# A change to a kernel

A Trainium2 kernel in Tile. Each change is traced through the code before it is run; then its result is given, and at the end why.

## The inputs

From the reference program:

~~~python
D_MODEL = 1024
BATCH = 1
SEQ = 512
DEPTH = 1
ROPE_THETA = 500000.0
NORM_EPS = 1e-6
BLOCK_Q = 128
MLA_HEADS = 8
MLA_NOPE_DIM = 64
MLA_ROPE_DIM = 32
MLA_QK_DIM = MLA_NOPE_DIM + MLA_ROPE_DIM
MLA_V_DIM = 64
MLA_Q_RANK = 384
MLA_KV_RANK = 256
MLA_WIDTH = MLA_HEADS * MLA_V_DIM
DIFF_HEADS = 4
DIFF_HEAD_DIM = 64
DIFF_V_DIM = 2 * DIFF_HEAD_DIM
DIFF_ROT_DIM = DIFF_HEAD_DIM // 4
DIFF_QK_WIDTH = DIFF_HEADS * 2 * DIFF_HEAD_DIM
DIFF_WIDTH = DIFF_HEADS * DIFF_V_DIM
N_BRANCHES = 2
IN_SIZES = (MLA_Q_RANK, MLA_KV_RANK, MLA_ROPE_DIM, DIFF_QK_WIDTH, DIFF_QK_WIDTH, DIFF_WIDTH, N_BRANCHES * D_MODEL)
IN_WIDTH = MLA_Q_RANK + MLA_KV_RANK + MLA_ROPE_DIM + 2 * DIFF_QK_WIDTH + DIFF_WIDTH + N_BRANCHES * D_MODEL
FFN_HIDDEN = ((-(-8 * D_MODEL // 3) + 255) // 256) * 256
kernel_name = "hybrid_mla_diffattn_gated_block"
_drawn_inputs = setup_inputs
def setup_inputs(seed: int = 0) -> dict:
    key = jax.random.key(seed)
    ks = jax.random.split(key, 24)
    def dense(k, fan_in, fan_out):
        return jax.random.normal(k, (DEPTH, fan_in, fan_out), jnp.float32) * fan_in ** -0.5
    def gain(k, n):
        return 1.0 + 0.02 * jax.random.normal(k, (DEPTH, n), jnp.float32)
    def small(k, n, s):
        return s * jax.random.normal(k, (DEPTH, n), jnp.float32)
    x = jax.random.normal(ks[0], (BATCH, SEQ, D_MODEL), jnp.float32)
    positions = jnp.broadcast_to(jnp.arange(SEQ, dtype=jnp.int32)[None, :], (BATCH, SEQ))
    return {
        "x": x,
        "positions": positions,
        "norm_mix_g": gain(ks[1], D_MODEL),
        "w_in": dense(ks[2], D_MODEL, IN_WIDTH),
        "b_gate": small(ks[3], N_BRANCHES * D_MODEL, 0.1),
        "mla_q_norm_g": gain(ks[4], MLA_Q_RANK),
        "mla_w_uq": dense(ks[5], MLA_Q_RANK, MLA_HEADS * MLA_QK_DIM),
        "mla_kv_norm_g": gain(ks[6], MLA_KV_RANK),
        "mla_w_ukv": dense(ks[7], MLA_KV_RANK, MLA_HEADS * (MLA_NOPE_DIM + MLA_V_DIM)),
        "diff_lambda_q1": small(ks[8], DIFF_HEAD_DIM, 0.1),
        "diff_lambda_k1": small(ks[9], DIFF_HEAD_DIM, 0.1),
        "diff_lambda_q2": small(ks[10], DIFF_HEAD_DIM, 0.1),
        "diff_lambda_k2": small(ks[11], DIFF_HEAD_DIM, 0.1),
        "diff_subln_g": gain(ks[12], DIFF_V_DIM),
        "w_branch_mla": dense(ks[13], MLA_WIDTH, D_MODEL),
        "w_branch_diff": dense(ks[14], DIFF_WIDTH, D_MODEL),
        "w_out": dense(ks[15], D_MODEL, D_MODEL),
        "norm_ffn_g": gain(ks[16], D_MODEL),
        "w_ffn_gate": dense(ks[17], D_MODEL, FFN_HIDDEN),
        "w_ffn_up": dense(ks[18], D_MODEL, FFN_HIDDEN),
        "w_ffn_down": dense(ks[19], FFN_HIDDEN, D_MODEL),
        "norm_final_g": 1.0 + 0.02 * jax.random.normal(ks[20], (D_MODEL,), jnp.float32),
    }
def setup_inputs(seed=0):
    import zlib
    import numpy as np
    out = dict(_drawn_inputs(seed))
    spreads = {}
    factors = {'norm_mix_g': 3.187,
     'b_gate': 3.348,
     'mla_q_norm_g': 8.0,
     'mla_kv_norm_g': 8.0,
     'diff_lambda_k1': 8.0,
     'diff_lambda_q2': 8.0,
     'diff_subln_g': 75.877,
     'norm_ffn_g': 13.108,
     'norm_final_g': 25.828}
    for name, (base, spread) in spreads.items():
        noise = np.random.default_rng([zlib.crc32(name.encode()), seed]).standard_normal(out[name].shape)
        drawn = base * np.exp(spread * noise) if base else spread * noise
        out[name] = __import__('jax').numpy.asarray(drawn.astype(out[name].dtype))
    for name, factor in factors.items():
        out[name] = (out[name] * factor).astype(out[name].dtype)
    return out
~~~

## The kernel

This version passes the check below.

~~~python
import math
from contextlib import ExitStack
import numpy as np
import concourse.bacc as bacc
import concourse.bass as bass
import concourse.tile as tile
from concourse import mybir
from concourse.bass_utils import run_bass_kernel_spmd
from concourse.masks import make_causal_mask, make_identity
F32 = mybir.dt.float32
F32R = mybir.dt.float32r
BF16 = mybir.dt.bfloat16
I32 = mybir.dt.int32
AF = mybir.ActivationFunctionType
ALU = mybir.AluOpType
AX = mybir.AxisListType
PSUM = bass.MemoryType.PSUM
P = 128
S = 512
D = 1024
KD = D // P
NB = S // P
EPS = 1e-6
THETA = 500000.0
HID = 2816
NF = HID // P
LAMBDA_INIT = 0.8 - 0.6 * math.exp(-0.3 * 0)
QR, KVR, RD = 384, 256, 32
C_KV, C_DQ, C_DK, C_DV, C_G = 384, 672, 1184, 1696, 2208
MLA_SCALE = 96.0 ** -0.5
DIFF_SCALE = 64.0 ** -0.5
OFF = (0, 512, 896, 1152)
MAGIC = 12582912.0
TWO_PI = 6.283185
BUFS = dict(X=2, L=23, P=6, PT=1, raw=3, w=3, t=5, sm=24)
LOADS = "r x0 A0 i A2 x1 A4 A6 x2 x3 B0 B2 B4 B6".split()
START = "r t0 d6 a0 a1 a2 a3 t1 s0 s1 a4 a5 a6 a7 t23 s2 s3 b0 b1 b2 b3 b4 b5 b6 b7".split()
TAB_T = 2
NORM_LATE = True
W_POOL = "a0 a1 a4 b0 b1 b2 b3 b4 b5 b6 b7".split()
W_DVE = "b0 b1 b2 b3 b4 b5 b6 b7".split()
TR2 = 'sc'
ROT_DVE = True
N_WARM = 8
P_POOL = (0, 1)
P_DVE = ()
ROPE_DVE = False
W_ENG0 = ['act', 'pool']
W_ENG = ['dve', 'pool']
FILL = [[("gate", 0, 0)], [], [("pe", 0), ("mr", 0), ("gate", 0, 1), ("mv", 0)]]
FILL_MLA = [[("mqk", 1), ("mr", 1), ("v", 0), ("pe", 1)],
            [("mqk", 2), ("mr", 2), ("v", 1), ("mv", 1)],
            [("mqk", 3), ("mr", 3), ("qk", 0)],
            [("qk", 1)]]
FILL_DIFF = [[("qk", 2), ("gate", 0, 2)],
             [("qk", 3), ("gate", 0, 3), ("gate", 0, 4)],
             [("gate", 0, 5), ("gate", 0, 6), ("gate", 0, 7)],
             [("gate", 1, m) for m in range(KD)]]
FILL_END = []
PBUFS = dict(mm=3, sc=2, tr=2, pv=1)
def _inv_2pi_pieces():
    from fractions import Fraction
    v = Fraction(1) / (2 * Fraction("3.14159265358979323846264338327950288419716939937510582"))
    out = []
    for bits in (14, 26, 38, 50, 62):
        q = Fraction(round(v * 2 ** bits), 2 ** bits)
        out.append(float(q))
        v -= q
    return out
def _constants():
    f = np.float32(-math.log(THETA)) * np.arange(16, dtype=np.float32) * np.float32(2.0 / RD)
    inv = np.exp(f.astype(np.float32)).astype(np.float32)
    cst = np.zeros((P, 4, P), np.float32)
    col = np.zeros((P, 2), np.float32)
    for q in range(4):
        col[32 * q:32 * q + 16, 0] = inv
        for r in range(P):
            d = r % 64
            if d < 16:
                cst[32 * q + 2 * (d % 8), 0, r] = 1.0
                cst[32 * q + 2 * (d % 8), 1, r] = -1.0 if d < 8 else 1.0
            d = r % 32
            cst[32 * q + d % 16, 2, r] = 1.0
            cst[32 * q + d % 16, 3, r] = -1.0 if d < 16 else 1.0
    for r in range(P):
        col[r, 1] = 0.0 if r % 64 < 16 else 1.0
    return np.concatenate([cst.reshape(P, 4 * P), col], axis=1)
def build(ctx, nc, tc, a, out):
    sb = ctx.enter_context(tc.tile_pool(name="sb", bufs=1))
    pp = ctx.enter_context(tc.tile_pool(name="pp", bufs=2, space=PSUM))
    uid = [0]
    def nm(s):
        uid[0] += 1
        return f"{s}_{uid[0]}"
    def T(tag, shape, dtype):
        return sb.tile(shape, dtype, name=nm(tag), tag=tag, bufs=BUFS[tag])
    def PS(tag):
        return pp.tile([P, 512], F32, name=nm("ps_" + tag), tag=tag, bufs=PBUFS[tag])
    def L_():
        return T("L", [P, 2, S], F32R)
    def LF():
        return T("L", [P, 1024], F32)
    def tmp():
        return T("t", [P, S], F32)
    def sm(w=1):
        return T("sm", [P, w], F32)
    def r32(ap):
        return ap.bitcast(F32)
    def dma(o, i):
        nc.sync.dma_start(out=o, in_=i)
    tc.cur_priority = 1000000
    ahead = [1000]
    class urgent:
        def __enter__(self):
            self.saved = tc.cur_priority
            tc.cur_priority = ahead[0]
        def __exit__(self, *e):
            ahead[0] = tc.cur_priority
            tc.cur_priority = self.saved
    def kview(name, c0, n, k0=0, kn=None):
        w = a[name][0]
        kn = kn or (w.shape[0] // P - k0)
        return w[k0 * P:(k0 + kn) * P, c0:c0 + n].rearrange("(k p) n -> p k n", p=P)
    LOG_EXP = "natural_log_exp_and_others"
    table = [nc.scalar.preload_act_table_set(LOG_EXP)]
    def load_log_exp(after):
        with tc.issue_after(after.ins):
            table[0] = nc.scalar.preload_act_table_set(LOG_EXP)
    def log_exp(**kw):
        with tc.issue_after(table[0].ins):
            return nc.scalar.activation(**kw)
    warm = T("P", [P, S], BF16)
    nc.vector.memset(warm, 0.0)
    warm_ps = PS("pv")
    def dummies(n):
        for _ in range(n):
            nc.tensor.matmul(out=warm_ps, lhsT=warm[:, :P], rhs=warm, start=True, stop=True)
    xts = [LF() for _ in range(NB)]
    ones = sb.tile([P, P], F32, name="ones")
    nc.vector.memset(ones, 1.0)
    def load_x(t):
        for c in range(2):
            dma(xts[t][:, c * S:(c + 1) * S], a["x"][0, t * P:(t + 1) * P, c * S:(c + 1) * S])
    misc = T("PT", [P, 2560], F32)
    lat_raw = [T("w", [P, 2, 1024], F32R) for _ in range(3)]
    def latent_load(b, k):
        c0, n = ((0, QR), (C_KV, KVR + RD))[b]
        if b == 1 and k == 6:
            v = misc[:, 11 * P:11 * P + 2 * n]
        else:
            i = k % 4 if b == 0 else k
            v = r32(lat_raw[k // 4 if b == 0 else 2]).rearrange("p a b -> p (a b)")[:, i * n:(i + 2) * n]
        v = v.rearrange("p (a b) -> p a b", a=2)
        dma(v, kview("w_in", c0, n, k, 2))
        for j in range(2):
            lat_w[k + j][b] = v[:, j, :]
    lat_w = [[None, None] for _ in range(KD)]
    ccol = sb.tile([P, 2], F32, name="ccol")
    cst, lv = misc[:, 0:4 * P], misc[:, 4 * P:6 * P].rearrange("p (i d) -> p i d", i=4)
    ang, turn, pos_i, rows, ah = [misc[:, i * P:(i + 1) * P] for i in range(6, 11)]
    pos_i, rows, ah = pos_i.bitcast(I32), rows[0:30], ah.bitcast(F32R)
    cols = sb.tile([P, 30], F32, name="cols")
    R_BG, R_QG, R_KG, R_SG, R_XG = 0, 16, 19, 21, 22
    def col(r):
        return cols[:, r:r + 1]
    def small_inputs():
        dma(ccol, a["cst"][:, 4 * P:4 * P + 2])
        dma(pos_i, a["positions"])
    for step in LOADS:
        k = int(step[1:] or 0)
        if step[0] == "x":
            load_x(k)
        elif step[0] == "r":
            dma(rows, a["rows"])
        elif step[0] == "i":
            small_inputs()
        else:
            latent_load("AB".index(step[0]), k)
    def columns():
        dummies(N_WARM)
        pc = PS("sc")
        nc.tensor.transpose(out=pc[:, :30], in_=rows, identity=ident[:30, :30])
        nc.vector.tensor_copy(out=cols, in_=pc[:, :30])
        nc.vector.tensor_scalar(out=cols[:, R_SG:R_SG + 1], in0=cols[:, R_SG:R_SG + 1], scalar1=1.0 - LAMBDA_INIT,
                                scalar2=None, op0=ALU.mult)
    ident = sb.tile([P, P], F32, name="ident")
    make_identity(nc, ident)
    mask = sb.tile([P, S], BF16, name="mask")
    nc.gpsimd.memset(mask[:, :S - P], 0.0)
    make_causal_mask(nc, mask[:, S - P:], mask_val=-3.0e38)
    last_exp = [None]
    def rsqrt(ss, n, w=1):
        v, y, z = sm(w), sm(w), sm(w)
        nc.vector.tensor_scalar(out=v, in0=ss, scalar1=1.0 / n, scalar2=EPS, op0=ALU.mult, op1=ALU.add)
        log_exp(out=y, in_=v, func=AF.Ln)
        last_exp[0] = log_exp(out=y, in_=y, func=AF.Exp, scale=-0.5)
        if w == 1:
            nc.vector.tensor_scalar(out=z, in0=v, scalar1=y, scalar2=y, op0=ALU.mult, op1=ALU.mult)
        else:
            nc.vector.tensor_mul(out=z, in0=y, in1=y)
            nc.vector.tensor_mul(out=z, in0=z, in1=v)
        nc.vector.tensor_scalar(out=z, in0=z, scalar1=-0.5, scalar2=1.5, op0=ALU.mult, op1=ALU.add)
        nc.vector.tensor_mul(out=y, in0=y, in1=z)
        return y
    def split(src, hi, lo, scale=1.0):
        if isinstance(scale, float):
            nc.scalar.activation(out=hi, in_=src, func=AF.Copy, scale=scale)
        else:
            nc.scalar.activation(out=hi, in_=src, func=AF.Identity, scale=scale)
        if isinstance(scale, float) and scale == 1.0:
            nc.vector.tensor_sub(out=lo, in0=src, in1=r32(hi))
        else:
            nc.vector.scalar_tensor_tensor(out=lo, in0=src, scalar=scale, in1=r32(hi),
                                           op0=ALU.mult, op1=ALU.subtract)
    w_eng = list(W_ENG0)
    def round_hi(o, i):
        if w_eng[0] == 'act':
            nc.scalar.activation(out=o, in_=i, func=AF.Copy)
        else:
            nc.vector.tensor_copy(out=o, in_=i)
    def round_lo(o, i, hi):
        (nc.vector if w_eng[1] == 'dve' else nc.gpsimd).tensor_sub(out=o, in0=i, in1=r32(hi))
    def weights(src, n0, n1, pick=None):
        raw = T("raw", [P, 1024], F32)
        n = n0 * n1
        rv = raw[:, :n].rearrange("p (a b) -> p a b", a=n0)
        if isinstance(src, list):
            for i, s_ in enumerate(src):
                dma(rv[:, i, :].rearrange("p (h d) -> p h d", h=s_.shape[1]), s_)
        else:
            dma(rv, src)
        w = T("w", [P, 2, 1024], F32R)
        if pick is None:
            round_hi(w[:, 0, :n], raw[:, :n])
            round_lo(w[:, 1, :n], raw[:, :n], w[:, 0, :n])
        else:
            nk = sum(h * (d1 - d0) for h, d0, d1 in pick)
            wv = [w[:, s, :n0 * nk].rearrange("p (a b) -> p a b", a=n0) for s in range(2)]
            c = 0
            for h, d0, d1 in pick:
                src_ = rv.rearrange("p a (h e) -> p a h e", h=h)[:, :, :, d0:d1]
                hi, lo = [v[:, :, c:c + h * (d1 - d0)].rearrange("p a (h e) -> p a h e", h=h) for v in wv]
                c += h * (d1 - d0)
                round_hi(hi, src_)
                round_lo(lo, src_, hi)
            n = n0 * nk
        return [w[:, i, :n].rearrange("p (a b) -> p a b", a=n0) for i in range(2)]
    def mm3(o, lhs, rhs, start, stop):
        (lh, ll), (rh, rl) = lhs, rhs
        nc.tensor.matmul(out=o, lhsT=lh, rhs=rh, start=start, stop=False)
        nc.tensor.matmul(out=o, lhsT=lh, rhs=rl, start=False, stop=False)
        return nc.tensor.matmul(out=o, lhsT=ll, rhs=rh, start=False, stop=stop)
    def norm_transpose(xt, g, dst, t, junk):
        ss = sm()
        nc.scalar.activation(out=junk, in_=xt, func=AF.Square, accum_out=ss)
        rs = rsqrt(ss, D)
        nc.vector.scalar_tensor_tensor(out=junk, in0=xt, scalar=rs, in1=g, op0=ALU.mult, op1=ALU.mult)
        for h in range(2):
            pt = PS("tr")
            for k in range(4):
                nc.tensor.transpose(out=pt[:, k * P:(k + 1) * P], in_=junk[:, (4 * h + k) * P:(4 * h + k + 1) * P],
                                    identity=ident)
            split(pt.rearrange("p (k n) -> p k n", k=4), dst[h][:, :, 0, t * P:(t + 1) * P],
                  dst[h][:, :, 1, t * P:(t + 1) * P])
    def norm_tiles():
        return [T("X", [P, 4, 2, S], F32R) for _ in range(2)]
    xn = norm_tiles()
    def latent_weights(b, k):
        raw = lat_w[k][b]
        n = (QR, KVR + RD)[b]
        w = T("L", [P, 2, n], F32R)
        if "ab"[b] + str(k) in W_DVE:
            nc.vector.tensor_copy(out=w[:, 0, :], in_=raw)
        else:
            nc.scalar.activation(out=w[:, 0, :], in_=raw, func=AF.Copy)
        (nc.gpsimd if "ab"[b] + str(k) in W_POOL else nc.vector).tensor_sub(out=w[:, 1, :], in0=raw, in1=r32(w[:, 0, :]))
        lat_w[k][b] = [w[:, s, :] for s in range(2)]
    x_ss = sm(NB)
    last_t, last_hi = [None], [None]
    def scaled_transpose(t0, t1):
        n = t1 - t0
        for k0 in range(0, KD, 4 // n):
            pt = PS("tr" if k0 // (4 // n) % 2 == 0 else TR2)
            c = 0
            for k in range(k0, k0 + 4 // n):
                for t in range(t0, t1):
                    last_t[0] = nc.tensor.transpose(out=pt[:, c:c + P], in_=xts[t][:, k * P:(k + 1) * P], identity=ident)
                    c += P
            parts = [[pt[:, (k - k0) * n * P:(k - k0 + 1) * n * P]]
                     + [xn[k // 4][:, k % 4, s_, t0 * P:t1 * P] for s_ in range(2)] + [col(R_XG + k)]
                     for k in range(k0, k0 + 4 // n)]
            for src, hi, lo, g in parts:
                last_hi[0] = nc.scalar.activation(out=hi, in_=src, func=AF.Identity, scale=g)
            for src, hi, lo, g in parts:
                nc.vector.scalar_tensor_tensor(out=lo, in0=src, scalar=g, in1=r32(hi), op0=ALU.mult, op1=ALU.subtract)
    def x_square(t):
        with tc.issue_after(last_hi[0].ins):
            nc.scalar.activation(out=xts[t], in_=xts[t], func=AF.Square, accum_out=x_ss[:, t:t + 1])
    for step in START:
        k = int(step[1:2] or 0)
        if step[0] == "r":
            columns()
        elif step[0] == "d":
            with tc.issue_after(last_t[0].ins):
                dummies(int(step[1:]))
        elif step[0] in "ab":
            latent_weights("ab".index(step[0]), k)
        else:
            if step[0] == "s":
                x_square(k)
            else:
                scaled_transpose(k, int(step[-1]) + 1)
    dma(cst, a["cst"][:, 0:4 * P])
    dma(misc[:, 4 * P:6 * P], a["lambdas"].broadcast_to([P, 256]))
    def xa(k, sl=slice(None)):
        return [xn[k // 4][:, k % 4, s, sl] for s in range(2)]
    x_rs = rsqrt(x_ss, D, NB)
    x_ms = sm(NB)
    nc.vector.tensor_mul(out=x_ms, in0=x_rs, in1=x_rs)
    lp = lv[:, 0:4:2, :]
    nc.vector.tensor_mul(out=lp, in0=lv[:, 0:4:2, :], in1=lv[:, 1:4:2, :])
    ls = sm(2)
    nc.vector.tensor_reduce(out=ls, in_=lp, axis=AX.X, op=ALU.add)
    log_exp(out=ls, in_=ls, func=AF.Exp)
    neg_lam = sb.tile([P, 1], F32, name="neg_lam")
    nc.vector.tensor_sub(out=neg_lam, in0=ls[:, 1:2], in1=ls[:, 0:1])
    nc.vector.tensor_scalar(out=neg_lam, in0=neg_lam, scalar1=LAMBDA_INIT, scalar2=None, op0=ALU.subtract)
    rot = nc.vector if ROT_DVE else nc.gpsimd
    rot.tensor_copy(out=ang, in_=pos_i)
    rot.tensor_scalar(out=ang, in0=ang, scalar1=ccol[:, 0:1], scalar2=0.0, op0=ALU.mult, op1=ALU.add)
    nc.vector.tensor_copy(out=ah, in_=ang)
    ahl, acc, ry, rx = [v[:, c:c + 2 * P].rearrange("p (s n) -> p s n", s=2) for v in (tmp(), tmp()) for c in (0, 2 * P)]
    rot.tensor_copy(out=ahl[:, 0, :], in_=r32(ah))
    rot.tensor_sub(out=ahl[:, 1, :], in0=ang, in1=ahl[:, 0, :])
    for j, c in enumerate(_inv_2pi_pieces()):
        rot.tensor_scalar(out=ry, in0=ahl, scalar1=c, scalar2=MAGIC, op0=ALU.mult, op1=ALU.add)
        rot.tensor_scalar(out=ry, in0=ry, scalar1=MAGIC, scalar2=0.0, op0=ALU.subtract, op1=ALU.add)
        rot.tensor_scalar(out=rx, in0=ahl, scalar1=c, scalar2=0.0, op0=ALU.mult, op1=ALU.add)
        if j == 0:
            rot.tensor_sub(out=acc, in0=rx, in1=ry)
        else:
            rot.tensor_sub(out=rx, in0=rx, in1=ry)
            rot.tensor_add(out=acc, in0=acc, in1=rx)
    rot.tensor_add(out=turn, in0=acc[:, 0, :], in1=acc[:, 1, :])
    for _ in range(2):
        rot.tensor_scalar(out=ry[:, 0, :], in0=turn, scalar1=MAGIC, scalar2=0.0, op0=ALU.add, op1=ALU.add)
        rot.tensor_scalar(out=ry[:, 0, :], in0=ry[:, 0, :], scalar1=MAGIC, scalar2=0.0, op0=ALU.subtract, op1=ALU.add)
        rot.tensor_sub(out=turn, in0=turn, in1=ry[:, 0, :])
    turn_c = ry[:, 1, :]
    nc.scalar.activation(out=turn_c, in_=turn, func=AF.Abs)
    nc.vector.tensor_scalar(out=turn_c, in0=turn_c, scalar1=-1.0, scalar2=0.25, op0=ALU.mult, op1=ALU.add)
    trig = []
    last_sin = last_exp[0]
    for src in (turn_c, turn):
        tg = tmp()
        nc.gpsimd.memset(tg, 0.0)
        for q in range(4):
            with tc.issue_after(last_sin.ins):
                last_sin = nc.scalar.activation(out=tg[32 * q:32 * q + 32, q * P:(q + 1) * P],
                                                in_=src[32 * q:32 * q + 32, :], func=AF.Sin, scale=TWO_PI)
        th = [T("P", [P, S], F32R) for _ in range(2)]
        nc.vector.tensor_copy(out=th[0], in_=tg)
        nc.vector.tensor_sub(out=th[1], in0=tg, in1=r32(th[0]))
        trig.append(th)
    load_log_exp(last_sin)
    latn = [LF() for _ in range(NB)]
    lat_ss = [sm(NB), sm(NB)]
    lat_mm = [None]
    def latent(b, t0=0, t1=NB):
        c0, n, ncol = ((0, QR, QR), (QR, KVR + RD, KVR))[b]
        for t in range(t0, t1):
            ps = PS("pv" if t == 3 and b == 0 else "mm")
            for k in range(KD):
                lat_mm[0] = mm3(ps[:, :n], xa(k, slice(t * P, (t + 1) * P)), lat_w[k][b], k == 0, k == KD - 1)
            nc.scalar.activation(out=latn[t][:, c0:c0 + ncol], in_=ps[:, :ncol], func=AF.Square,
                                 accum_out=lat_ss[b][:, t:t + 1])
            nc.scalar.activation(out=latn[t][:, c0:c0 + n], in_=ps[:, :n], func=AF.Copy)
    def latent_norm(b):
        c0, ncol = ((0, QR), (QR, KVR))[b]
        nc.vector.tensor_mul(out=lat_ss[b], in0=lat_ss[b], in1=x_ms)
        rs = rsqrt(lat_ss[b], ncol, NB)
        nc.vector.tensor_mul(out=rs, in0=rs, in1=x_rs)
        for t in range(NB):
            l = latn[t][:, c0:c0 + ncol]
            nc.vector.tensor_scalar(out=l, in0=l, scalar1=rs[:, t:t + 1], scalar2=None, op0=ALU.mult)
            if b == 1:
                l = latn[t][:, c0 + ncol:c0 + ncol + RD]
                nc.vector.tensor_scalar(out=l, in0=l, scalar1=x_rs[:, t:t + 1], scalar2=None, op0=ALU.mult)
    lat = []
    def latents(n):
        for b in range(len(lat), n):
            pt = PS("tr")
            for t in range(NB):
                nc.tensor.transpose(out=pt[:, t * P:(t + 1) * P], in_=latn[t][:, b * P:(b + 1) * P], identity=ident)
            l = L_()
            split(pt, l[:, 0, :], l[:, 1, :], col(R_QG + b))
            lat.append(l)
    gates, gate_tiles = {}, {}
    def gate(b, m):
        w = weights(kview("w_in", C_G + b * D + m * P, P), KD, P)
        ps = PS("mm")
        for k in range(KD):
            mm3(ps, [w[s][:, k, :] for s in range(2)], xa(k), k == 0, k == KD - 1)
        if m % 2 == 0:
            gate_tiles[b, m] = LF()
        gates[b, m] = gate_tiles[b, m - m % 2][:, (m % 2) * S:(m % 2 + 1) * S]
        nc.vector.tensor_mul(out=gates[b, m], in0=ps, in1=x_rms)
    def sigmoids(after, bs):
        with tc.issue_after(after.ins):
            for b in bs:
                for m in range(KD):
                    last = nc.scalar.activation(out=gates[b, m], in_=gates[b, m], func=AF.Sigmoid,
                                                bias=col(R_BG + 8 * b + m), scale=1.0)
        load_log_exp(last)
    qk = {}
    def fill(work):
        for kind, *args in work:
            if kind == "gate":
                gate(*args)
            elif kind == "v":
                diff_v(*args)
            elif kind == "qk":
                qk[args[0]] = diff_qk(*args)
            elif kind == "pe":
                pe[args[0]] = mla_pe(*args)
            elif kind == "mv":
                mv[args[0]] = mla_v(*args)
            elif kind == "mqk":
                mqk[args[0]] = mla_qk(*args)
            elif kind == "mr":
                mla_rope(args[0], mqk[args[0]], pe[args[0] // 2])
    latent(0)
    latent_norm(0)
    latent(1, 0, TAB_T)
    ps = PS("sc")
    diag = tmp()
    for t in range(NB):
        nc.vector.tensor_scalar(out=diag[:, t * P:(t + 1) * P], in0=ident, scalar1=x_rs[:, t:t + 1], scalar2=None, op0=ALU.mult)
    with tc.issue_after(lat_mm[0].ins):
        nc.tensor.matmul(out=ps, lhsT=ones, rhs=diag, start=True, stop=True)
    x_rms = sb.tile([P, S], F32, name="x_rms")
    nc.vector.tensor_copy(out=x_rms, in_=ps)
    sel_r = T("P", [P, 4 * P], F32R)
    nc.vector.tensor_copy(out=sel_r, in_=cst)
    tabs = []
    for i in range(4):
        pt = PS("tr")
        for j in range(2):
            with tc.issue_after(lat_mm[0].ins):
                nc.tensor.matmul(out=pt, lhsT=sel_r[:, i * P:(i + 1) * P], rhs=trig[i % 2][j], start=j == 0, stop=j == 1)
        tb = sb.tile([P, S], F32, name=f"tab{i}")
        if i == 0:
            nc.vector.scalar_tensor_tensor(out=tb, in0=pt, scalar=ccol[:, 1:2], in1=x_rms, op0=ALU.add, op1=ALU.mult)
        elif i == 1:
            nc.vector.tensor_mul(out=tb, in0=pt, in1=x_rms)
        else:
            nc.scalar.activation(out=tb, in_=pt, func=AF.Copy)
        tabs.append(tb)
    cos_d, sin_d, cos_m, sin_m = tabs
    latent(1, TAB_T, NB)
    latents(3)
    latent_norm(1)
    fill(FILL[0])
    latents(5)
    fill(FILL[1])
    shuf_m = [i ^ 16 for i in range(32)]
    shuf_d = [i ^ 8 if i < 16 else i for i in range(32)]
    def rotate(src, cos, sin, shuf, n=P, eng=nc.vector):
        u, s = tmp(), tmp()
        nc.vector.stream_shuffle(out=s[:n], in_=src, mask=shuf)
        nc.vector.tensor_mul(out=u[:n], in0=src, in1=cos[:n])
        eng.tensor_mul(out=s[:n], in0=s[:n], in1=sin[:n])
        eng.tensor_add(out=u[:n], in0=u[:n], in1=s[:n])
        return u[:n]
    def rope(src, hi, lo, cos, sin, shuf, scale, n=P):
        split(rotate(src, cos, sin, shuf, n), hi, lo, scale)
    def diff_project(c0):
        w = weights(kview("w_in", c0, P), KD, P)
        ps = PS("mm")
        for k in range(KD):
            mm3(ps, [w[s][:, k, :] for s in range(2)], xa(k), k == 0, k == KD - 1)
        return rotate(ps, cos_d, sin_d, shuf_d, eng=nc.vector if ROPE_DVE else nc.gpsimd)
    low, high = slice(0, 64), slice(64, P)
    def diff_qk(h):
        u = diff_project(C_DQ + h * P)
        q, k = L_(), L_()
        if h % 2 == 0:
            q_lo.append(L_())
        ql = q_lo[-1][:, h % 2, :]
        for m, own, other in ((0, low, high), (1, high, low)):
            split(u[own], q[own, m, :], ql[own], DIFF_SCALE)
            dma(r32(q[other, m, :]), r32(q[own, m, :]))
        u = diff_project(C_DK + h * P)
        for m, own, other in ((0, low, high), (1, high, low)):
            split(u[own], k[own, m, :], k[other, m, :])
        return [[(q[:, m, :], k[:, m, :]), (ql[own], k[own, m, :])] for m, own in ((0, low), (1, high))]
    q_lo = []
    dv = []
    def diff_v(c):
        w = [weights(kview("w_in", C_DV + c * 256, 256, k0, 4), 4, 256) for k0 in (0, 4)]
        for tp in range(2):
            ps = PS("mm")
            for t in range(2):
                for k in range(KD):
                    mm3(ps[:, t * 256:(t + 1) * 256], xa(k, slice((2 * tp + t) * P, (2 * tp + t + 1) * P)),
                        [w[k // 4][s][:, k % 4, :] for s in range(2)], k == 0, k == KD - 1)
            l = L_()
            for t in range(2):
                cs = slice(t * 256, (t + 1) * 256)
                split(ps[:, cs], l[:, 0, cs], l[:, 1, cs], x_rs[:, 2 * tp + t:2 * tp + t + 1])
            dv.append(l)
    def rope_key():
        pt = PS("tr")
        for t in range(NB):
            nc.tensor.transpose(out=pt[0:RD, t * P:(t + 1) * P], in_=latn[t][:, 640:672], identity=ident)
        kpe = L_()[0:RD]
        rope(pt[0:RD, :], kpe[:, 0, :], kpe[:, 1, :], cos_m, sin_m, shuf_m, 1.0, RD)
        return kpe
    def scores(maps, i):
        n = (i + 1) * P
        pss = [PS("sc") for _ in maps]
        last = len(maps[0][0]) - 1
        for j in range(last + 1):
            for ps, (products, _) in zip(pss, maps):
                q, k = products[j]
                nc.tensor.matmul(out=ps[:, :n], lhsT=q[:, i * P:n], rhs=k[:, 0:n], start=j == 0, stop=j == last)
        rs = []
        for ps, (_, m) in zip(pss, maps):
            neg_max, s, r = sm(), sm(), sm()
            nc.vector.tensor_tensor_reduce(out=m, in0=ps[:, :n], in1=mask[:, S - n:], scale=-1.0, scalar=3.4e38,
                                           op0=ALU.add, op1=ALU.min, accum_out=neg_max)
            last_exp[0] = log_exp(out=m, in_=m, func=AF.Exp, bias=neg_max, scale=-1.0, accum_out=s)
            nc.vector.reciprocal(out=r, in_=s)
            rs.append(r)
        return rs
    def prob_tiles():
        c = T("P", [P, S], F32)
        yield c[:, 0:P]
        yield c[:, P:3 * P]
        for i in (2, 3):
            yield T("P", [P, S], F32)[:, :(i + 1) * P]
    def transposed(blocks):
        pt = T("PT", [P, 2, 1280], F32R)
        for js in ((0,), (1,), (2, 3)):
            ps = PS("tr")
            c = 0
            for j in js:
                for i in range(j, NB):
                    nc.tensor.transpose(out=ps[:, c:c + P], in_=blocks[i][:, j * P:(j + 1) * P], identity=ident)
                    c += P
            o0 = OFF[js[0]]
            split(ps[:, :c], pt[:, 0, o0:o0 + c], pt[:, 1, o0:o0 + c])
        return pt
    def values(pt, v):
        ps = PS("pv")
        for n_, (vs, s) in enumerate(((0, 0), (0, 1), (1, 0))):
            for j in range(NB):
                nc.tensor.matmul(out=ps[:, j * P:S], lhsT=v(j, vs), rhs=pt[:, s, OFF[j]:OFF[j] + S - j * P],
                                 start=n_ == 0 and j == 0, stop=n_ == 2 and j == NB - 1)
        return ps
    ones_r = sb.tile([P, P], F32R, name="ones_r")
    nc.vector.tensor_copy(out=ones_r, in_=ones)
    eps = sb.tile([P, 1], F32, name="eps")
    nc.gpsimd.memset(eps, EPS)
    def diff_head(h, products):
        blocks = []
        for i, p1 in enumerate(prob_tiles()):
            p2 = T("P", [P, S], F32)[:, :(i + 1) * P]
            r1, r2 = scores(list(zip(products, (p1, p2))), i)
            nc.vector.tensor_scalar(out=p2, in0=p2, scalar1=r2, scalar2=neg_lam, op0=ALU.mult, op1=ALU.mult)
            nc.vector.scalar_tensor_tensor(out=p1, in0=p1, scalar=r1, in1=p2, op0=ALU.mult, op1=ALU.add)
            blocks.append(p1)
        pt = transposed(blocks)
        ps = values(pt, lambda j, s: dv[(h // 2) * 2 + j // 2][:, s, (j % 2) * 256 + (h % 2) * P:
                                                              (j % 2) * 256 + (h % 2) * P + P])
        o32, sq = tmp(), tmp()
        nc.scalar.activation(out=o32, in_=ps, func=AF.Copy)
        nc.scalar.activation(out=sq, in_=ps, func=AF.Square)
        sqs = L_()
        sqs = [sqs[:, 0, :], sqs[:, 1, :]]
        nc.vector.tensor_copy(out=sqs[0], in_=sq)
        nc.gpsimd.tensor_sub(out=sqs[1], in0=sq, in1=r32(sqs[0]))
        return o32, sqs
    def diff_norm(o32, sqs):
        ps = PS("tr")
        for s in range(2):
            nc.tensor.matmul(out=ps, lhsT=ones_r, rhs=sqs[s], start=s == 0, stop=s == 1)
        y, u = tmp(), tmp()
        log_exp(out=y, in_=ps, func=AF.Ln, scale=1.0 / P, bias=eps)
        last_exp[0] = log_exp(out=y, in_=y, func=AF.Exp, scale=-0.5)
        nc.vector.scalar_tensor_tensor(out=u, in0=ps, scalar=P * EPS, in1=y, op0=ALU.add, op1=ALU.mult)
        nc.vector.scalar_tensor_tensor(out=u, in0=u, scalar=-0.5 / P, in1=y, op0=ALU.mult, op1=ALU.mult)
        nc.gpsimd.tensor_mul(out=o32, in0=o32, in1=y)
        nc.vector.scalar_tensor_tensor(out=u, in0=u, scalar=1.5, in1=o32, op0=ALU.add, op1=ALU.mult)
        o = L_()
        split(u, o[:, 0, :], o[:, 1, :], col(R_SG))
        return o
    def mla_pe(g):
        w = weights([a["mla_w_uq"][0][k * P:(k + 1) * P, :].rearrange("p (h d) -> p h d", d=96)
                     [:, 4 * g:4 * g + 4, 64:96] for k in range(3)], 3, P)
        ps = PS("mm")
        for k in range(3):
            mm3(ps, [w[s][:, k, :] for s in range(2)], [lat[k][:, s, :] for s in range(2)], k == 0, k == 2)
        pe = L_()
        rope(ps, pe[:, 0, :], pe[:, 1, :], cos_m, sin_m, shuf_m, MLA_SCALE)
        return pe
    def mla_qk(p):
        q, k = [L_(), L_()], [L_(), L_()]
        w = weights(kview("mla_w_uq", p * 192, 192), 3, 192, [(2, 0, 64)])
        ps = PS("mm")
        for c in range(3):
            mm3(ps, [w[s][:, c, :] for s in range(2)], [lat[c][:, s, :] for s in range(2)], c == 0, c == 2)
        for h in range(2):
            split(ps[64 * h:64 * h + 64, :], q[h][0:64, 0, :], q[h][0:64, 1, :], MLA_SCALE)
        w = weights(kview("mla_w_ukv", p * 256, 256), 2, 256, [(2, 0, 64)])
        ps = PS("mm")
        for c in range(2):
            mm3(ps, [w[s][:, c, :] for s in range(2)], [lat[3 + c][:, s, :] for s in range(2)], c == 0, c == 1)
        for h in range(2):
            split(ps[64 * h:64 * h + 64, :], k[h][0:64, 0, :], k[h][0:64, 1, :])
        return list(zip(q, k))
    def mla_rope(p, qk, pe):
        for h, (q, k) in enumerate(qk):
            r0 = 32 * (2 * (p % 2) + h)
            dma(r32(q[64:96, :, :]), r32(pe[r0:r0 + 32, :, :]))
            dma(r32(k[64:96, :, :]), r32(kpe))
    def mla_v(g):
        w = weights(kview("mla_w_ukv", g * 512, 512), 2, 512, [(4, 64, 128)])
        v = []
        for tp in range(2):
            ps = PS("mm")
            for t in range(2):
                for k in range(2):
                    mm3(ps[:, t * 256:(t + 1) * 256],
                        [lat[3 + k][:, s, (2 * tp + t) * P:(2 * tp + t + 1) * P] for s in range(2)],
                        [w[s][:, k, :] for s in range(2)], k == 0, k == 1)
            l = T("L", [P, 2, 4, 2, 64], F32R)
            pv = ps.rearrange("p (t h d) -> p t h d", t=2, h=4)
            split(pv, l[:, :, :, 0, :], l[:, :, :, 1, :])
            v.append(l)
        return v
    def mla_head(qk, v, pair, o, h):
        q, k = qk[h]
        blocks = []
        for i, p in enumerate(prob_tiles()):
            r, = scores([([(q[0:96, a_, :], k[0:96, b_, :]) for a_, b_ in ((0, 0), (0, 1), (1, 0))], p)], i)
            if i in P_POOL:
                nc.gpsimd.tensor_scalar(out=p, in0=p, scalar1=r, scalar2=0.0, op0=ALU.mult, op1=ALU.add)
            elif i in P_DVE:
                nc.vector.tensor_scalar(out=p, in0=p, scalar1=r, scalar2=None, op0=ALU.mult)
            else:
                nc.scalar.activation(out=p, in_=p, func=AF.Copy, scale=r)
            blocks.append(p)
        pt = transposed(blocks)
        c = 2 * (pair % 2) + h
        ps = PS("pv")
        for s in range(2):
            for j in range(NB):
                nc.tensor.matmul(out=ps[:, j * P:S], lhsT=v[j // 2][:, j % 2, c, :, :].rearrange("p s d -> p (s d)"),
                                 rhs=pt[:, s, OFF[j]:OFF[j] + S - j * P], start=s == 0 and j == 0,
                                 stop=s == 1 and j == NB - 1)
        u = tmp()[:64]
        nc.scalar.activation(out=u, in_=ps[64:P, :], func=AF.Copy)
        nc.vector.tensor_add(out=u, in0=ps[0:64, :], in1=u)
        rows = slice(64 * h, 64 * h + 64)
        split(u, o[rows, 0, :], o[rows, 1, :])
    def branch(b, m, o):
        w = weights(kview(("w_branch_mla", "w_branch_diff")[b], m * P, 256), 4, 256)
        for i in range(2):
            ps = PS("mm")
            for k in range(4):
                mm3(ps, [w[s][:, k, i * P:(i + 1) * P] for s in range(2)], [o[k][:, s, :] for s in range(2)],
                    k == 0, k == 3)
            g = gates[b, m + i]
            nc.vector.tensor_mul(out=g, in0=g, in1=ps)
    mqk, pe, mv = {}, {}, {}
    fill([("mqk", 0)])
    kpe = rope_key()
    fill(FILL[2])
    o_mla = []
    for p in range(4):
        o = L_()
        o_mla.append(o)
        w_eng[:] = W_ENG
        fill(FILL_MLA[p])
        with urgent():
            for h in range(2):
                mla_head(mqk[p], mv[p // 2], p, o, h)
    o_diff, parts = [], []
    for h in range(4):
        fill(FILL_DIFF[h])
        with urgent():
            if NORM_LATE:
                parts.append(diff_head(h, qk[h]))
                if h > 0:
                    o_diff.append(diff_norm(*parts[h - 1]))
            else:
                if h > 0:
                    o_diff.append(diff_norm(*parts[h - 1]))
                parts.append(diff_head(h, qk[h]))
    with urgent():
        o_diff.append(diff_norm(*parts[3]))
    fill(FILL_END)
    sigmoids(last_exp[0], (0, 1))
    for m in range(0, KD, 2):
        branch(0, m, o_mla)
    merged = []
    for m in range(0, KD, 2):
        branch(1, m, o_diff)
        for i in range(m, m + 2):
            g = gates[0, i]
            nc.vector.tensor_add(out=g, in0=g, in1=gates[1, i])
            mt = L_()
            split(g, mt[:, 0, :], mt[:, 1, :])
            merged.append(mt)
    wo = {}
    for c in range(8):
        half, kp = c // 4, c % 4
        raw = T("raw", [P, 1024], F32)
        dma(raw.rearrange("p (a b) -> p a b", a=2), kview("w_out", half * S, S, 2 * kp, 2))
        w = None
        if c < 3:
            w = T("w", [P, 2, 1024], F32R)
        elif c == 3:
            w = T("PT", [P, 2, 1280], F32R)
        for i in range(2):
            if w is not None:
                wi = [w[:, s, i * S:(i + 1) * S] for s in range(2)]
            else:
                wl = L_()
                wi = [wl[:, s, :] for s in range(2)]
            nc.scalar.activation(out=wi[0], in_=raw[:, i * S:(i + 1) * S], func=AF.Copy)
            nc.vector.tensor_sub(out=wi[1], in0=raw[:, i * S:(i + 1) * S], in1=r32(wi[0]))
            wo[half, 2 * kp + i] = wi
    g_ffn = LF()
    dma(g_ffn, a["norm_ffn_g"].broadcast_to([P, D]))
    hn = norm_tiles()
    x1 = []
    for t in range(NB):
        xt = LF()
        dma(xt, a["x"][0, t * P:(t + 1) * P, :])
        x1.append(xt)
    for t, half in ((0, 0), (1, 0), (0, 1), (1, 1), (2, 0), (2, 1), (3, 0), (3, 1)):
        xs = x1[t][:, half * S:(half + 1) * S]
        ps = PS("mm")
        for k in range(KD):
            mm3(ps, [merged[k][:, s, t * P:(t + 1) * P] for s in range(2)], wo[half, k], k == 0, k == KD - 1)
        nc.vector.tensor_add(out=xs, in0=xs, in1=ps)
        if half == 1:
            with urgent():
                norm_transpose(x1[t], g_ffn, hn, t, T("L", [P, D], F32))
    w_eng[:] = ["act", "dve"]
    def ffn_product(ps, w, c0, c1):
        for k in range(KD):
            mm3(ps[:, c0:c1], [w[s][:, k, :] for s in range(2)], [hn[k // 4][:, k % 4, s, c0:c1] for s in range(2)],
                k == 0, k == KD - 1)
    products = [(f, n) for f in range(NF) for n in ("w_ffn_gate", "w_ffn_up")]
    early = []
    for f, n in products[:3]:
        w = weights(kview(n, f * P, P), KD, P)
        ps = PS("mm")
        ffn_product(ps, w, 0, 256)
        early.append((ps, w))
    hid = []
    gate_ps = None
    for n_, (f, n) in enumerate(products):
        if n_ < 3:
            ps, w = early[n_]
            ffn_product(ps, w, 256, 512)
        else:
            w = weights(kview(n, f * P, P), KD, P)
            ps = PS("mm")
            ffn_product(ps, w, 0, 512)
        if n == "w_ffn_gate":
            gate_ps = ps
            continue
        g = tmp()
        with tc.issue_after(last_exp[0].ins):
            last_silu = nc.scalar.activation(out=g, in_=gate_ps, func=AF.Silu)
        nc.vector.tensor_mul(out=g, in0=g, in1=ps)
        if f < 2:
            if f == 0:
                two = T("PT", [P, 2, 1280], F32R)
            hl = [two[:, f, s * S:(s + 1) * S] for s in range(2)]
        else:
            ht = L_()
            hl = [ht[:, s, :] for s in range(2)]
        split(g, hl[0], hl[1])
        hid.append(hl)
    load_log_exp(last_silu)
    g_fin = []
    for half in range(2):
        gf = T("P", [P, S], F32)
        dma(gf, a["norm_final_g"].rearrange("(o n) -> o n", o=1)[:, half * S:(half + 1) * S].broadcast_to([P, S]))
        g_fin.append(gf)
    sums = [[sm() for _ in range(2)] for t in range(NB)]
    def finish(t, half, ps):
        xs = x1[t][:, half * S:(half + 1) * S]
        nc.vector.tensor_add(out=xs, in0=xs, in1=ps)
        nc.scalar.activation(out=tmp(), in_=xs, func=AF.Square, accum_out=sums[t][half])
        nc.gpsimd.tensor_mul(out=xs, in0=xs, in1=g_fin[half])
        if half == 1:
            nc.vector.tensor_add(out=sums[t][0], in0=sums[t][0], in1=sums[t][1])
            rs = rsqrt(sums[t][0], D)
            nc.vector.tensor_scalar(out=xs, in0=xs, scalar1=rs, scalar2=None, op0=ALU.mult)
            dma(out[0, t * P:(t + 1) * P, S:D], xs)
            xs = x1[t][:, 0:S]
            nc.scalar.activation(out=xs, in_=xs, func=AF.Copy, scale=rs)
            dma(out[0, t * P:(t + 1) * P, 0:S], xs)
    for half in range(2):
        acc = [PS(t_) for t_ in (("mm", "mm", "mm", "sc") if half == 0 else ("sc", "tr", "tr", "pv"))]
        def down(t, w, k0):
            for k in range(2):
                mm3(acc[t], [hid[k0 + k][s][:, t * P:(t + 1) * P] for s in range(2)],
                    [w[s][:, k, :] for s in range(2)], k0 + k == 0, k0 + k == NF - 1)
        last = []
        for k0 in range(0, NF, 2):
            w = weights(kview("w_ffn_down", half * S, S, k0, 2), 2, S)
            if half == 1 and k0 >= NF - 6:
                last.append((w, k0))
                continue
            for t in range(NB):
                down(t, w, k0)
        for t in range(NB):
            for w, k0 in last:
                down(t, w, k0)
            finish(t, half, acc[t])
_ROWS = ["b_gate", "mla_q_norm_g", "mla_kv_norm_g", "diff_subln_g", "norm_mix_g"]
_LAMBDAS = ["diff_lambda_q1", "diff_lambda_k1", "diff_lambda_q2", "diff_lambda_k2"]
_INPUTS = ["x", "w_in", "mla_w_uq", "mla_w_ukv", "w_branch_mla", "w_branch_diff", "w_out", "norm_ffn_g",
           "w_ffn_gate", "w_ffn_up", "w_ffn_down", "norm_final_g"]
def _layout(inputs):
    arrays = {n: np.ascontiguousarray(inputs[n]) for n in _INPUTS}
    arrays["rows"] = np.concatenate([np.reshape(inputs[n], (-1, P)) for n in _ROWS])
    arrays["lambdas"] = np.concatenate([np.reshape(inputs[n], (1, -1)) for n in _LAMBDAS], axis=1)
    arrays["positions"] = np.repeat(np.reshape(inputs["positions"], (NB, P)), 32, axis=0)
    arrays["cst"] = _constants()
    return arrays
def kernel(**inputs):
    nc = bacc.Bacc("TRN2", target_bir_lowering=False, num_devices=1)
    arrays = _layout(inputs)
    a = {n: nc.dram_tensor(n, v.shape, mybir.dt.from_np(v.dtype), kind="ExternalInput").ap()
         for n, v in arrays.items()}
    out = nc.dram_tensor("out", (1, S, D), F32, kind="ExternalOutput").ap()
    with tile.TileContext(nc, schedule_with_timeline_sim=True) as tc, ExitStack() as ctx:
        build(ctx, nc, tc, a, out)
    r = run_bass_kernel_spmd(nc, [arrays], core_ids=[0])
    return r.results[0]["out"]
~~~

## The check

Each version is built for the chip and then run in the instruction-level simulator with its race detector on. The run must end, and the outputs must be finite and agree with the reference within bounds. A version can fail by a data race, a semaphore race, a deadlock, NaN or inf, wrong values, a read of memory that it has not written, or a refusal by the build. The simulator fills memory that was never written with NaN and refuses most reads of bytes that still belong to an earlier tile. Tile gives a tile its slot at its first write; tiles of one tag take their slots in the order in which the code first writes them, while other ready work may be reordered; a deadlock over slots is found when the kernel is built.

## Change 1, to the kernel above

~~~diff
--- before.py
+++ after.py
@@ -37,6 +37,7 @@
 START = "r t0 d6 a0 a1 a2 a3 t1 s0 s1 a4 a5 a6 a7 t23 s2 s3 b0 b1 b2 b3 b4 b5 b6 b7".split()
 TAB_T = 2
 NORM_LATE = True
+LAST = 256
 W_POOL = "a0 a1 a4 b0 b1 b2 b3 b4 b5 b6 b7".split()
 W_DVE = "b0 b1 b2 b3 b4 b5 b6 b7".split()
 TR2 = 'sc'
@@ -793,38 +794,48 @@
         gf = T("P", [P, S], F32)
         dma(gf, a["norm_final_g"].rearrange("(o n) -> o n", o=1)[:, half * S:(half + 1) * S].broadcast_to([P, S]))
         g_fin.append(gf)
-    sums = [[sm() for _ in range(2)] for t in range(NB)]
-    def finish(t, half, ps):
-        xs = x1[t][:, half * S:(half + 1) * S]
+    base = {}
+    def finish(t, c0, c1, ps):
+        xs = x1[t][:, c0:c1]
+        g = g_fin[c0 // S][:, c0 % S:c0 % S + c1 - c0]
+        ss, b = sm(), sm()
         nc.vector.tensor_add(out=xs, in0=xs, in1=ps)
-        nc.scalar.activation(out=tmp(), in_=xs, func=AF.Square, accum_out=sums[t][half])
-        nc.gpsimd.tensor_mul(out=xs, in0=xs, in1=g_fin[half])
+        nc.scalar.activation(out=tmp()[:, :c1 - c0], in_=xs, func=AF.Square, accum_out=ss)
+        nc.gpsimd.tensor_mul(out=xs, in0=xs, in1=g)
+        nc.vector.tensor_scalar(out=b, in0=ss, scalar1=1.0 / D, scalar2=base.get(t, EPS), op0=ALU.mult, op1=ALU.add)
+        if c1 == D:
+            y, z = sm(), sm()
+            log_exp(out=y, in_=ss, func=AF.Ln, scale=1.0 / D, bias=base[t])
+            log_exp(out=y, in_=y, func=AF.Exp, scale=-0.5)
+            nc.vector.tensor_scalar(out=z, in0=b, scalar1=y, scalar2=y, op0=ALU.mult, op1=ALU.mult)
+            nc.vector.tensor_scalar(out=z, in0=z, scalar1=-0.5, scalar2=1.5, op0=ALU.mult, op1=ALU.add)
+            xs, x0 = x1[t][:, S:D], x1[t][:, 0:S]
+            nc.scalar.activation(out=x0, in_=x0, func=AF.Copy, scale=y)
+            nc.vector.tensor_scalar(out=xs, in0=xs, scalar1=y, scalar2=z, op0=ALU.mult, op1=ALU.mult)
+            dma(out[0, t * P:(t + 1) * P, S:D], xs)
+            nc.vector.tensor_scalar(out=x0, in0=x0, scalar1=z, scalar2=None, op0=ALU.mult)
+            dma(out[0, t * P:(t + 1) * P, 0:S], x0)
+        base[t] = b
+    for half in range(2):
+        acc = [(t, 0, S, PS(tag)) for t, tag in enumerate(("mm", "mm", "mm", "sc") if half == 0 else ("sc", "tr", "tr"))]
         if half == 1:
-            nc.vector.tensor_add(out=sums[t][0], in0=sums[t][0], in1=sums[t][1])
-            rs = rsqrt(sums[t][0], D)
-            nc.vector.tensor_scalar(out=xs, in0=xs, scalar1=rs, scalar2=None, op0=ALU.mult)
-            dma(out[0, t * P:(t + 1) * P, S:D], xs)
-            xs = x1[t][:, 0:S]
-            nc.scalar.activation(out=xs, in_=xs, func=AF.Copy, scale=rs)
-            dma(out[0, t * P:(t + 1) * P, 0:S], xs)
-    for half in range(2):
-        acc = [PS(t_) for t_ in (("mm", "mm", "mm", "sc") if half == 0 else ("sc", "tr", "tr", "pv"))]
-        def down(t, w, k0):
+            acc += [(NB - 1, 0, LAST, PS("pv")), (NB - 1, LAST, S, PS("mm"))]
+        def down(t, c0, c1, ps, w, k0):
             for k in range(2):
-                mm3(acc[t], [hid[k0 + k][s][:, t * P:(t + 1) * P] for s in range(2)],
-                    [w[s][:, k, :] for s in range(2)], k0 + k == 0, k0 + k == NF - 1)
+                mm3(ps[:, :c1 - c0], [hid[k0 + k][s][:, t * P:(t + 1) * P] for s in range(2)],
+                    [w[s][:, k, c0:c1] for s in range(2)], k0 + k == 0, k0 + k == NF - 1)
         last = []
         for k0 in range(0, NF, 2):
             w = weights(kview("w_ffn_down", half * S, S, k0, 2), 2, S)
             if half == 1 and k0 >= NF - 6:
                 last.append((w, k0))
                 continue
-            for t in range(NB):
-                down(t, w, k0)
-        for t in range(NB):
+            for a_ in acc:
+                down(*a_, w, k0)
+        for t, c0, c1, ps in acc:
             for w, k0 in last:
-                down(t, w, k0)
-            finish(t, half, acc[t])
+                down(t, c0, c1, ps, w, k0)
+            finish(t, half * S + c0, half * S + c1, ps[:, :c1 - c0])
 _ROWS = ["b_gate", "mla_q_norm_g", "mla_kv_norm_g", "diff_subln_g", "norm_mix_g"]
 _LAMBDAS = ["diff_lambda_q1", "diff_lambda_k1", "diff_lambda_q2", "diff_lambda_k2"]
 _INPUTS = ["x", "w_in", "mla_w_uq", "mla_w_ukv", "w_branch_mla", "w_branch_diff", "w_out", "norm_ffn_g",
~~~

### Trace

1. The diff, hunk by hunk.
- Hunk 1 adds `LAST = 256`.
- Hunk 2a rewrites `finish(t, c0, c1, ps)`: `sums` and the `rsqrt` call go. New are a dict `base`, "sm" tiles `ss, b, y, z`, a sliced "t" junk tile and an `Ln` with an AP bias.
- Hunk 2b makes `acc` a list of `(t, c0, c1, ps)`. Half 1 has five PSUM tiles (sc, tr, tr, pv, mm). `down` slices `ps[:, :c1 - c0]` and `w[s][:, k, c0:c1]`.

2. Order of `finish` calls. Half 0: (0,0,512), (1,0,512), (2,0,512), (3,0,512). Half 1: (0,512,1024), (1,512,1024), (2,512,1024), (3,512,768), (3,768,1024). `c1 == D` holds for calls 5, 6, 7 and 9. Is `base[t]` set before `bias=base[t]` reads it? Calls 1 to 4 end with `base[t] = b`, and call 8 replaces `base[3]`. All four keys exist, each naming a tile written by `tensor_scalar(out=b, ...)`.

3. Indices. `g = g_fin[c0 // S][:, c0 % S:c0 % S + c1 - c0]`: call 1 gives `g_fin[0][:, 0:512]`, call 8 `g_fin[1][:, 0:256]`, call 9 `g_fin[1][:, 256:512]`. These match `xs` columns 0:512, 512:768 and 768:1024. In `down`, `w[s]` is [128, 2, 512] holding output columns `half*S` onward. The pv tile takes `w[s][:, k, 0:256]`, the mm tile `w[s][:, k, 256:512]`, each into `ps[:, :256]`. `finish` reads `ps[:, :c1 - c0]`, exactly the columns written, so the unwritten upper half of those banks is never read.

4. Arithmetic. For t = 0: call 1 gives b0 = ss0/1024 + EPS; call 5 gives b = ss1/1024 + b0, the full mean square plus EPS. `Ln` computes ln(ss/D + base[t]); `base[t] = b` is the last line of `finish`, so the bias is still the previous partial and the argument equals b. For t = 3: b0, then b1 = ss1/D + b0, then b = ss2/D + b1. EPS enters once, by `base.get(t, EPS)`. y = exp(-0.5 ln b); z = 1.5 - 0.5·b·y·y. The old `rsqrt` returned y·z. Now `x0` gets `scale=y` and then `scalar1=z`; `xs` gets `scalar1=y, scalar2=z`. Both halves carry y·z once. The square precedes `tensor_mul(out=xs, in0=xs, in1=g)` in program order on the same bytes, a write-after-read that Tile tracks, so the sums are of the ungained values.

5. Call 9 rebinds `xs` to `x1[3][:, 512:1024]`. Columns 512:768 were added and gained in call 8, 768:1024 in call 9; each column gets `g` once and the scale once. The two DMAs per t cover S:D and 0:S, so all of `out` is written once.

6. Accumulation groups. NF = 22, k0 = 0, 2, …, 20. In half 1, k0 = 0…14 run at once over all five tiles, and k0 = 16, 18, 20 (`k0 >= NF - 6`) are deferred. `start` is `k0 + k == 0`, `stop` is `k0 + k == 21`, reached at k0 = 20, k = 1. The Trainium skill, "PSUM — Partial Sum Buffer", states that a first matmul clears the written-bits of its whole bank on the 32-partition quadrants it writes, so two open groups that both start in one bank and, as here, write all 128 partitions would clash. The two halves of t = 3 come from separate `PS()` calls, each a [128, 512] fp32 tile of 2048 bytes, one bank apiece. No bank holds two groups.

7. PSUM slots. PBUFS: mm 3, sc 2, tr 2, pv 1, eight banks. Half 0 holds mm×3 and sc×1. Half 1 asks for sc (second slot), tr×2, pv and a fourth mm. Can the fourth mm wait on something that waits on it? It needs one half-0 mm tile released. The tile of t = 0 is last read by `tensor_add(out=xs, in0=xs, in1=ps)` in call 1, which needs only half-0 matmuls and `x1[0]`. Those matmuls need half-0 "w" tiles, first written before any half-1 "w" tile. Half-1 "w" tiles for k0 = 0, 2, 4 can fill the three slots only as half-0 tiles release them, so they block nothing of half 0. The k0 = 0 tile is held until the mm matmuls run, which follow call 1's add. The dependency points backward in program order only; there is no cycle.

8. The "w" tag, 3 slots. `last` holds exactly three tiles, k0 = 16, 18, 20. They take slots freed by k0 = 10, 12, 14, whose readers are all in the immediate loop. Three held against three slots fits, and no later "w" tile is asked for.

9. The "sm" tag, 24 slots. New tiles: calls 1 to 4 take 2 each (8), calls 5, 6, 7 take 4 each (12), call 8 takes 2, call 9 takes 4: 26 in all, more than 24. Live at once is far less: each `ss` dies in its own call, and the four half-0 `b` live until calls 5, 6, 7, 8. Peak in program order is four `b` plus four tiles. If slots rotated strictly, tiles 25 and 26 (`y`, `z` of call 9) would reuse those of tiles 1 and 2, `ss` and `b` of call 1, last read in calls 1 and 5. Both readers precede call 9. Earlier long-lived "sm" tiles (`x_rs`, last read in `diff_v`) are done. The order of first writes ss, b, y, z matches the code.

10. Operand legality.
- `scalar1=1.0 / D, scalar2=<AP>` mixes an immediate with an fp32 pointer scalar; `scalar_tensor_tensor` and `tensor_scalar` elsewhere take either kind, and the Trainium skill, "VectorE: DVE Perf Modes", only requires two [P, 1] scalars to share a dtype. `y` and `z` are both F32.
- `Ln` with float scale and [128, 1] SBUF bias: `func(scale * in + bias)` with a pointer bias is the form of ACTIVATE.
- GpSimd's `tensor_mul` touches `x1` and `g_fin`, both SBUF.
- fp32r matmuls with 256 output columns are within the 512 limit, with a contiguous innermost slice.
- Every operand starts at partition 0, so no split-quadrant VectorE input arises.

11. Table and ordering. `log_exp` issues after `table[0]`, reloaded by `load_log_exp(last_silu)`; ln and exp share that set. The chain on `x0` is GpSimd gain, ScalarE scale, VectorE scale, DMA, all on one tile's bytes under Tile's tracking; no manual semaphore is added or removed. The removed `rsqrt` set `last_exp[0]`, whose last reader is the Silu loop, earlier. b ≥ 1e-6 keeps the logarithm finite.

12. Weighing. Indices, sums and normalisation reproduce the old result, and SBUF does not grow. The riskiest new access is the fourth `PS("mm")`, written at k0 = 0 of half 1; its slot is freed by `nc.vector.tensor_add(out=xs, in0=xs, in1=ps)` of half 0, which depends on nothing in half 1. A slot deadlock there ranks first among the residual risks, a refusal of the mixed scalar form second. The version is expected to pass.

Verdict before the run: it passes the check (chance of passing: 90 in 100).

### Result

The version deadlocked.

~~~text
DeadlockException: Deadlock detected!
Tile L_964_5510 (needed by I-5511, InstActivation from kernel.py::208) is waiting for a slot of tag 'L' of pool 'sb' (bufs=23); all of that tag's slots are held by L_750_3666, L_751_3668, L_752_3670, L_753_3672, L_812_4256, L_820_4322, L_828_4388, L_836_4454, L_844_4520, L_852_4586, L_860_4652, L_868_4718, L_876_4784, L_884_4850, L_892_4916, L_900_4982, L_908_5048, L_916_5114, L_924_5180, L_932_5246, L_940_5312, L_948_5378, L_956_5444.
Tile w_1015_5946 (needed by I-5947, InstActivation from kernel.py::219) is waiting for a slot of tag 'w' of pool 'sb' (bufs=3); all of that tag's slots are held by w_1011_5876, w_1013_5911, w_992_5814.
Tile raw_1020_6049 (needed by I-6050, InstDMACopy from kernel.py::111) is waiting for a slot of tag 'raw' of pool 'sb' (bufs=3); all of that tag's slots are held by raw_1014_5944, raw_1016_5979, raw_1018_6014.
Tile ps_mm_1009_5873 (needed by I-5903, InstMatmult from kernel.py::251) is waiting for a slot of tag 'mm' of pool 'pp' (bufs=3); all of that tag's slots are held by ps_mm_967_5518, ps_mm_968_5519, ps_mm_969_5520.
If the tiles on a line above must be live at the same time, raise bufs= for their tag or give some of them another tag.
  line 856, in kernel: with tile.TileContext(nc, schedule_with_timeline_sim=True) as tc, ExitStack() as ctx:
~~~

## Trying a fix

The message shows a cycle. `L_964`, the pair for f = 21, finds 23 slots held: `L_750` to `L_753` are `x1`, and 19 are f = 2 to 20. That is 24 live tiles in 23 slots. Before the change, half 1's k0 = 2 products could release f = 2 early, because its four accumulators used the other banks. The fifth, `(NB - 1, LAST, S, PS("mm"))`, is `ps_mm_1009`. It waits for `ps_mm_967` to `ps_mm_969`, half 0's sums, which need f = 21. `w_992`, `w_1011` and `w_1013` are half 0's k0 = 20 and half 1's k0 = 0 and 2; `raw` backs up behind `w`. A repair can let half 0 finish without half 1. Nine accumulators exceed eight banks, so f = 21 goes to the P tag, keeping both pieces of t = 3.

~~~diff
--- before.py
+++ after.py
@@ -784,4 +784,6 @@
                 two = T("PT", [P, 2, 1280], F32R)
             hl = [two[:, f, s * S:(s + 1) * S] for s in range(2)]
+        elif f == NF - 1:
+            hl = [T("P", [P, S], F32R) for _ in range(2)]
         else:
             ht = L_()
~~~

L now needs four `x1` tiles and 19 hidden pairs, exactly 23. P holds the new pair and the two `g_fin` tiles, four of six slots, after the heads are done with it; a slot there has the same 2048 bytes, so SBUF does not grow. Half 0 can then finish and free an mm bank. The L count has no slack, and no later L tile is requested. The remaining risk is a numeric or race fault in `finish` that the deadlock hid, which looks small. Chance of passing: 91 in 100.

The patched version passed the check.

The run confirms that moving the f = 21 pair to the P tag ends the slot cycle; the patched version was not run on a chip. It cures the fault and keeps both pieces of t = 3, giving up two of P's spare slots. Tag L is left with no free slot. By the same count, another pair, such as f = 2, could move instead, which no run tested.

## Why change 1 failed

By Tile's rule, a tile gets its slot at its first write and gives it up after its last accessor, so more live tiles than slots is sound only if some reader can run early. Half 1's own banks allowed that before the change: with its k0 = 0 and 2 "w" tiles beside the one half 0 still held, it finished reading `hid[2]` before `hid[21]` was written.

On a chip. The build stops while the instructions are being ordered, so no program exists and nothing reaches a chip.

The trace in hindsight. Step 7 asked the right question of the fourth `PS("mm")` and closed it too early: "Those matmuls need half-0 "w" tiles" and "The dependency points backward in program order only; there is no cycle." It listed only one operand of `mm3`. The other, `hid[k0 + k]`, was assumed to be in place. No step counted tag "L", to which the diff adds no tile.

The count could be made from `L=23`, the four `LF()` tiles in `x1` and the line `ht = L_()`, before any run. It would have shown that half 1 had to run ahead of half 0's end, and so could not wait for a bank of half 0.

Step 12's "depends on nothing in half 1" is false for the same reason. The counts of steps 8 and 9 (three "w" tiles, 26 "sm" tiles) hold. The refusal of the mixed scalar form, which step 12 ranked second among the risks, did not occur: the patched version keeps that line of `finish` and passed.

To carry over. When a change makes a new accumulator wait for a full PSUM tag, follow every operand of the matmuls that free the slot, and count live tiles against `bufs` for their tags too, including tags the diff does not touch. A tag with more tiles than slots may depend on later code running early.
